# Moving the second layer's modulation weight loads onto a staging ring of their own, with the schedule, tap rows and buffers rearranged around it

A Trainium2 kernel in raw Bass, reviewed for correctness before it was run.

## The reference

~~~python
import math
import jax, jax.numpy as jnp
from jax import lax
import numpy as np
D_MODEL = 2048
BATCH = 1
SEQ = 256
DEPTH = 2
EXPAND = 2
W_MIX = EXPAND * D_MODEL
W_CONV = W_MIX // 2
CONV_GROUPS = 16
CONV_WIDTH = 3
N_RET_HEADS = 8
W_RET = W_MIX - W_CONV
RET_DV = W_RET // N_RET_HEADS
RET_DK = RET_DV // 2
W_QK = N_RET_HEADS * RET_DK
RET_CHUNK = 128
ROPE_THETA = 10000.0
NORM_EPS = 1e-6
W_IN_SPLITS = (W_CONV, W_CONV, W_CONV, W_CONV, W_QK, W_QK, W_RET, W_RET)
W_IN_TOTAL = sum(W_IN_SPLITS)
kernel_name = "hybrid_shortconv_retention_parallel_heads"
def _rmsnorm(x, gain):
    xf = x.astype(jnp.float32)
    y = xf * lax.rsqrt(jnp.mean(xf * xf, axis=-1, keepdims=True) + NORM_EPS)
    return (y * gain.astype(jnp.float32)).astype(x.dtype)
def _rope(t, positions):
    half = t.shape[-1] // 2
    inv_freq = ROPE_THETA ** (-jnp.arange(half, dtype=jnp.float32) / half)
    ang = positions.astype(jnp.float32)[..., None] * inv_freq
    cos, sin = jnp.cos(ang)[:, :, None, :], jnp.sin(ang)[:, :, None, :]
    tf = t.astype(jnp.float32)
    t1, t2 = tf[..., :half], tf[..., half:]
    return jnp.concatenate([t1 * cos - t2 * sin, t1 * sin + t2 * cos], axis=-1)
def _causal_short_conv(u, w):
    s = u.shape[1]
    up = jnp.pad(u, ((0, 0), (CONV_WIDTH - 1, 0), (0, 0)))
    return sum(w[k] * up[:, k:k + s] for k in range(CONV_WIDTH))
def _retention_chunkwise(q, k, v):
    b, s, h, dk = q.shape
    dv = v.shape[-1]
    n = s // RET_CHUNK
    log_gamma = jnp.log(1.0 - 2.0 ** (-5.0 - jnp.arange(h, dtype=jnp.float32)))
    idx = jnp.arange(RET_CHUNK, dtype=jnp.float32)
    diff = idx[:, None] - idx[None, :]
    decay_in = jnp.where(diff[None] >= 0,
                         jnp.exp(jnp.maximum(diff, 0.0)[None] * log_gamma[:, None, None]), 0.0)
    zeta = jnp.exp((RET_CHUNK - 1 - idx)[:, None] * log_gamma[None])
    xi = jnp.exp((idx + 1.0)[:, None] * log_gamma[None])
    gamma_chunk = jnp.exp(RET_CHUNK * log_gamma)
    qc = q.reshape(b, n, RET_CHUNK, h, dk)
    kc = k.reshape(b, n, RET_CHUNK, h, dk)
    vc = v.reshape(b, n, RET_CHUNK, h, dv)
    scores = jnp.einsum('bnihd,bnjhd->bnhij', qc, kc) * decay_in[None, None]
    inner = jnp.einsum('bnhij,bnjhe->bnihe', scores, vc)
    kv = jnp.einsum('bnjhd,bnjhe->bnhde', kc * zeta[None, None, :, :, None], vc)
    def step(state, kv_i):
        return gamma_chunk[None, :, None, None] * state + kv_i, state
    _, states_prev = lax.scan(step, jnp.zeros((b, h, dk, dv), jnp.float32), jnp.moveaxis(kv, 1, 0))
    states_prev = jnp.moveaxis(states_prev, 0, 1)
    cross = jnp.einsum('bnihd,bnhde->bnihe', qc, states_prev) * xi[None, None, :, :, None]
    return (inner + cross).reshape(b, s, h, dv)
def _head_groupnorm(y, gain):
    mu = jnp.mean(y, axis=-1, keepdims=True)
    var = jnp.mean(jnp.square(y - mu), axis=-1, keepdims=True)
    yn = (y - mu) * lax.rsqrt(var + NORM_EPS)
    return yn.reshape(y.shape[0], y.shape[1], -1) * gain.astype(jnp.float32)
def _mixer_layer(x, c, positions, norm_pre, norm_post, w_ada, b_ada, w_in, conv_w, gn_gain, w_out):
    b, s, _ = x.shape
    mod = jax.nn.silu(c) @ w_ada + b_ada
    shift, scale, gate = jnp.split(mod, 3, axis=-1)
    h = _rmsnorm(x, norm_pre) * (1.0 + scale[:, None, :]) + shift[:, None, :]
    z = h @ w_in
    offs = list(np.cumsum(W_IN_SPLITS)[:-1])
    gb, gcin, u, g_c, q, k, v, g_r = jnp.split(z, offs, axis=-1)
    y_conv = gb * _causal_short_conv(gcin * u, conv_w)
    y_conv = y_conv * jax.nn.silu(g_c)
    q = _rope(q.reshape(b, s, N_RET_HEADS, RET_DK), positions)
    k = _rope(k.reshape(b, s, N_RET_HEADS, RET_DK), positions) * (RET_DK ** -0.5)
    v = v.reshape(b, s, N_RET_HEADS, RET_DV).astype(jnp.float32)
    ret = _head_groupnorm(_retention_chunkwise(q, k, v), gn_gain).astype(x.dtype)
    y_ret = ret * jax.nn.silu(g_r)
    o = jnp.concatenate([y_conv, y_ret], axis=-1) @ w_out
    return x + gate[:, None, :] * _rmsnorm(o, norm_post)
def setup_inputs(seed: int = 0) -> dict:
    key = jax.random.key(seed)
    ks = jax.random.split(key, 12)
    f32 = jnp.float32
    x = jax.random.normal(ks[0], (BATCH, SEQ, D_MODEL), f32)
    c = jax.random.normal(ks[1], (BATCH, D_MODEL), f32)
    offset = jax.random.randint(ks[2], (BATCH, 1), 0, 1024, dtype=jnp.int32)
    positions = jnp.arange(SEQ, dtype=jnp.int32)[None, :] + offset
    norm_pre = 1.0 + 0.05 * jax.random.normal(ks[3], (DEPTH, D_MODEL), f32)
    norm_post = 1.0 + 0.05 * jax.random.normal(ks[4], (DEPTH, D_MODEL), f32)
    w_ada = 0.1 * D_MODEL ** -0.5 * jax.random.normal(ks[5], (DEPTH, D_MODEL, 3 * D_MODEL), f32)
    b_ada = 0.01 * jax.random.normal(ks[6], (DEPTH, 3 * D_MODEL), f32)
    w_in = D_MODEL ** -0.5 * jax.random.normal(ks[7], (DEPTH, D_MODEL, W_IN_TOTAL), f32)
    conv_w = CONV_WIDTH ** -0.5 * jax.random.normal(ks[8], (DEPTH, CONV_WIDTH, W_CONV), f32)
    gn_gain = 1.0 + 0.05 * jax.random.normal(ks[9], (DEPTH, W_RET), f32)
    w_out = W_MIX ** -0.5 * jax.random.normal(ks[10], (DEPTH, W_MIX, D_MODEL), f32)
    return {"x": x, "c": c, "positions": positions, "norm_pre": norm_pre, "norm_post": norm_post,
            "w_ada": w_ada, "b_ada": b_ada, "w_in": w_in, "conv_w": conv_w,
            "gn_gain": gn_gain, "w_out": w_out}
def reference(x, c, positions, norm_pre, norm_post, w_ada, b_ada, w_in, conv_w, gn_gain, w_out):
    for l in range(DEPTH):
        x = _mixer_layer(x, c, positions, norm_pre[l], norm_post[l], w_ada[l], b_ada[l],
                         w_in[l], conv_w[l], gn_gain[l], w_out[l])
    return x
_drawn_inputs = setup_inputs
def setup_inputs(seed=0):
    import zlib
    import numpy as np
    out = dict(_drawn_inputs(seed))
    spreads = {}
    factors = {'norm_pre': 6.423, 'norm_post': 8.0, 'b_ada': 3.971, 'gn_gain': 200.0}
    for name, (base, spread) in spreads.items():
        noise = np.random.default_rng([zlib.crc32(name.encode()), seed]).standard_normal(out[name].shape)
        drawn = base * np.exp(spread * noise) if base else spread * noise
        out[name] = __import__('jax').numpy.asarray(drawn.astype(out[name].dtype))
    for name, factor in factors.items():
        out[name] = (out[name] * factor).astype(out[name].dtype)
    return out
~~~

## The kernel before

This version passed the check below.

Parts that the change does not touch are left out, as marked.

~~~python
import math
from collections import namedtuple
from contextlib import ExitStack
from itertools import chain
import numpy as np
import concourse.bass as bass
from concourse import mybir
F32 = mybir.dt.float32
F32R = mybir.dt.float32r
I32 = mybir.dt.int32
ALU = mybir.AluOpType
ACT = mybir.ActivationFunctionType
P = 128
D = 2048
S = 256
LAYERS = 2
KT = D // P
NT = S // P
W_CONV = 2048
HEADS = 8
DK, DV = 128, 256
HALF = DK // 2
W_QK = HEADS * DK
CONV_K = 3
EPS = 1e-6
COL_GB, COL_GC, COL_U, COL_G = 0, W_CONV, 2 * W_CONV, 3 * W_CONV
COL_Q = 4 * W_CONV
COL_V = COL_Q + 2 * W_QK
COL_GR = COL_V + HEADS * DV
BLK = 512
TILES = BLK // P
CK = 4
GROUPS = KT // CK
TURNS = 4
NB = D // BLK
OUT_CH = 2 * D // (CK * P)
SLOTS = 4
RING = 4
COL = 32
QK, VV, GR, GC, UU, GG, GB = range(7)
BLOCKS = 7
BLOCK_COL = {VV: COL_V, GR: COL_GR, GC: COL_GC, UU: COL_U, GG: COL_G, GB: COL_GB}
OUT_ORDER = (0, 1, 2, 4, 5, 6, 7, 3)
PRM_B, PRM_PRE, PRM_GN, PRM_C, PRM_CW = 0, 96, 128, 160, 176
PRM = 272
FRONT_GROUPS = ((0, 2), (2, 2), (4, 4), (8, 4), (12, 4))
LAST_GROUP = len(FRONT_GROUPS) - 1
EARLY, EARLY_AFTER = (QK, VV, GR), 1
# ... lines 49 to 71 left out
CH = chunk_table()
AT_IN = {(c.l, c.j, c.b, c.g): n for n, c in enumerate(CH) if not c.out}
AT_OUT = {(c.l, c.j, c.g): n for n, c in enumerate(CH) if c.out}
FRONT = len(FRONT_GROUPS) * BLOCKS + len(EARLY)
HALVES = [sum(c.halves for c in CH[:n]) for n in range(len(CH) + 1)]
SPILL = 2
PART_NO, FIN_NO = {}, {}
# ... lines 79 to 83 left out
NEXT = AT_IN[1, 0, 0, 0]
BY_TILES = [(AT_OUT[l, NB - 1, OUT_CH - 2], AT_OUT[l, NB - 1, OUT_CH - 1]) for l in range(LAYERS)] + [(NEXT, NEXT + 1)]
IN_RING = [(n, h) for n, c in enumerate(CH) if n != NEXT for h in range(c.halves)]
RING_NO = {nh: u for u, nh in enumerate(IN_RING)}
UNITS = [(0, g, half, None) for g in range(GROUPS) for half in range(2)]
UNITS += [(1, g, None, i) for i in range(NT) for g in range(2)]
UNITS += [(1, g, half, None) for g in range(2, GROUPS) for half in range(2)]
UNIT = {u: k for k, u in enumerate(UNITS)}
COLUMNS = [(0, g, None) for g in range(len(FRONT_GROUPS))]
COLUMNS += [(1, g, i) for i in range(NT) for g in range(3)] + [(1, 3, None)]
COLUMN = {u: k for k, u in enumerate(COLUMNS)}
COLUMN[1, 2, None] = COLUMN[1, 2, NT - 1]
FRONT_CHUNKS = [(2 * g + part, kc) for g, (_, tiles) in enumerate(FRONT_GROUPS) for part in range(2)
                for kc in range(tiles)]
FRONT_FIRST = 2 * FRONT_GROUPS[0][1]
FRONT_BLOCKS = 2 * len(FRONT_GROUPS)
FRONT_VECTOR = {k: () for k in range(6)}
FRONT_VECTOR.update({6: (1, 3), 7: (1,), 8: (1, 3), 9: (1,)})
FRONT_LOAD = {2: 2, 4: 2, 7: 2, 9: 2, 11: 2, 14: 2, 15: 1, 16: 1, 17: 1, 18: 1, 19: 2, 20: 2,
              22: 1, 23: 1, 24: 1, 25: 1, 26: 2, 27: 2}
FRONT_USE = {1: ((2, 0), (2, 1)), 3: ((3, 0), (3, 1)), 7: ((4, 0), (4, 1)), 9: ((4, 2), (4, 3)),
# ... lines 105 to 109 left out
FRONT_ROW = {2: 2, 4: 3, 10: 4, 15: 5, 20: 6, 21: 7, 27: 8, 28: 9}
FRONT_SUM = FRONT_ROW
FRONT_MOD = {3: 2, 5: 3, 11: 4, 16: 5, 21: 6, 22: 7, 28: 8, 29: 9}
FRONT_H = {6: 1, 16: 2, 23: 3, 30: 4}
Steps_at = namedtuple("Steps_at", "rope radd trq qkt v scores p inner stats sgr yn mult tr yrhi yrlo"
                      " gcopy cu back tap sg gate ymul trg yhi ylo")
USUAL = Steps_at(rope=5, radd=6, trq=6, qkt=8, v=9, scores=7, p=9, inner=9, stats=11, sgr=13, yn=13, mult=14,
                 tr=14, yrhi=16, yrlo=17, gcopy=17, cu=21, back=22, tap=(22, 24, 25), sg=25, gate=29,
                 ymul=30, trg=30, yhi=32, ylo=33)
FIRST = Steps_at(rope=2, radd=3, trq=4, qkt=6, v=3, scores=6, p=8, inner=9, stats=11, sgr=7, yn=13, mult=13,
                 tr=17, yrhi=19, yrlo=20, gcopy=99, cu=8, back=9, tap=(11, 14, 15), sg=9, gate=10,
                 ymul=17, trg=21, yhi=23, ylo=24)
SECOND = USUAL._replace(gcopy=14, cu=18, back=19, tap=(19, 21, 22), sg=22, gate=26, ymul=27, trg=27, yhi=29, ylo=30)
ALL_TURNS = LAYERS * TURNS
MOST = 112
def base(t):
    return AT_IN[0, 0, 0, LAST_GROUP] if t == 0 else AT_IN[t // TURNS, t % TURNS, 0, 1 if t == 1 else 0]
def steps(t):
    return (FIRST, SECOND)[t] if t < 2 else USUAL
ADA = [(part, g) for g in range(GROUPS) for part in (1, 0)]
ADA_CHUNKS = [[base(t) + s for s in at] for t, at in (
    (1, (11, 12, 15, 16)), (1, (20, 22, 23, 24)), (2, (3, 4, 7, 8)), (2, (12, 15, 16, 17)),
    (2, (20, 21, 23, 26)), (3, (1, 3, 4, 7)), (3, (10, 12, 13, 15)), (3, (18, 20, 21, 23)))]
ADA_SUM = [base(t) + s for t, s in ((1, 18), (1, 24), (2, 10), (2, 18), (2, 27), (3, 8), (3, 16), (3, 24))]
GATE_CHUNKS, GATE_SUM, GATE_AT = (0, 2, 4, 5), 6, 7
def front_loaded(n):
    at = FRONT_FIRST + sum(count for m, count in FRONT_LOAD.items() if m < n)
    return FRONT_CHUNKS[at:at + FRONT_LOAD.get(n, 0)]
def on_vector(k, kc):
    return kc in FRONT_VECTOR[k]
def front_done(k, kc):
    upto = FRONT_CHUNKS[:FRONT_CHUNKS.index((k, kc)) + 1]
    return sum(on_vector(*c) == on_vector(k, kc) for c in upto)
def front_last(k):
    return max(kc for m, kc in FRONT_CHUNKS if m == k and not on_vector(k, kc))
def load_table():
    table = [("front", k, kc) for k, kc in FRONT_CHUNKS[:FRONT_FIRST]]
    for n, c in enumerate(CH):
        table.append(("w", n, 0))
        for m, at in enumerate(ADA_CHUNKS):
            if n in at:
                table.append(("ada", m, at.index(n)))
        if c.out and c.g in GATE_CHUNKS:
            table.append(("gate", NB * c.l + c.j, GATE_CHUNKS.index(c.g)))
        table += [("front", k, kc) for k, kc in front_loaded(n)]
    return table
LOADS = load_table()
RINGS = {True: [what for what in LOADS if what[0] == "front"], False: [what for what in LOADS if what[0] != "front"]}
PLACE = {what: i for ring in RINGS.values() for i, what in enumerate(ring)}
def stage_values():
    out = {}
    for ring in RINGS.values():
        at = [0] * SLOTS
        for i, (kind, n, kc) in enumerate(ring):
            at[i % SLOTS] += 32 if kind == "w" and not CH[n].out and CH[n].b == QK else 16
            out[kind, n, kc] = at[i % SLOTS]
    return out
STAGED = stage_values()
def build(nc, x, c, positions, norm_pre, norm_post, w_ada, b_ada, w_in, conv_w, gn_gain, w_out,
          consts, decay, out):
    ctx = ExitStack()
    with ctx:
        top = [-(-nc.sbuf_base // 64) * 64]
        def place(name, shape, dt=F32, at=None):
            offset = top[0] if at is None else at
            t = nc.alloc_sbuf_tensor_at(name, shape, dt, offset=offset)
# ... lines 176 to 183 left out
        def sem(name):
            return ctx.enter_context(nc.semaphore(name))
# ... lines 186 to 219 left out
        assert top[0] <= nc.sbuf_usable_end, top
        rows, _ = place("rows", [P, 2, D], F32, at_h)
        og, _ = place("og", [P, NT, D], F32, at_h + 4 * 2 * D)
        part, _ = place("part", [P, BLOCKS, NT, BLK], F32, at_yc)
        next_hi, _ = place("next_hi", [P, 2, 2, BLK], F32R, at_yr)
        next_lo, _ = place("next_lo", [P, 2, 2, BLK], F32R, at_yr + 4 * 4 * BLK)
        front_stage, _ = place("front_stage", [P, SLOTS - 1, CK, BLK], F32, at_yr)
        front_last_stage, _ = place("front_last_stage", [P, CK, BLK], F32, at_h + 4 * 2 * S * 3 * CK)
        early = [place(f"early{i}", [P, NT, BLK], F32, at)[0]
                 for i, at in enumerate((at_yr + 4 * 2 * S * 3 * CK, at_yr + 4 * 2 * S * (3 * CK + 2), at_yc + 4 * 2 * S * (3 * CK + 2)))]
        taps = [place(f"taps{j}", [P, CONV_K, BLK], F32, at_yr + 4 * 2 * S * 4 * (j + 1) + (0 if j else 4 * 2 * S * 4))[0]
                for j in range(TURNS - 1)]
        behind = [place(f"behind{j}", [P, 2, NT, BLK], F32, at_yc + 4 * 2 * S * 4 * j)[0] for j in range(TURNS)]
        behind_0, _ = place("behind_0", [P, 2, NT, BLK], F32, at_yr + 4 * 2 * S * 4)
        c_cols, _ = place("c_cols", [P, KT, COL], F32, at_r4)
        def wide(t):
            return t[:, :, :].rearrange("p a s -> p (a s)")
        def tok(t):
            return wide(t).rearrange("p (i n) -> p i n", i=NT)
        def psum(name):
            return ctx.enter_context(nc.psum_tensor(name, [P, NT, BLK], F32))
        Z = [psum("Z0"), psum("Z1")]
        A, B = psum("A"), psum("B")
        def four(t):
            return t[:, :, :].rearrange("p a (q s) -> p (a q) s", q=2)
        s_par = sem("params_loaded")
        s_x = sem("x_loaded")
        s_pos = sem("positions_loaded")
        s_dec = sem("decay_loaded")
        s_rows = sem("gate_rows_loaded")
        s_stage = [sem(f"stage_loaded{i}") for i in range(SLOTS)]
        s_fstage = [sem(f"front_stage_loaded{i}") for i in range(SLOTS)]
        s_hi = sem("w_hi_done")
        s_lo = sem("w_lo_done")
        s_pe = sem("half_chunks_multiplied")
        s_z = [sem(f"z_free{i}") for i in range(2)]
        s_tp = sem("params_transposed")
        s_prm = sem("params_copied")
        s_ones = sem("ones_set")
        s_cs = sem("c_silu_done")
        s_front = sem("front_chunk_multiplied")
# ... lines 261 to 331 left out
        def block_no(t, b):
            return CH[AT_IN[t // TURNS, t % TURNS, b, GROUPS - 1]].q
        def taken(t, b):
            if t == 0:
                return {QK: (s_zc, 1), GR: (s_sgr, 1), UU: (s_cu, 1), GG: (s_sg, 1), GB: (s_gate, 1)}[b]
# ... lines 337 to 371 left out
            return part[:, GR, :, :] if t == 0 else tok(R2)
        def yn_buf(t):
            return part[:, QK, :, :] if t == 0 else tok(R1)
        def p_buf(t):
            at = part[:, VV, :, :].rearrange("p a s -> p (a s)") if t < 2 else wide(R4)
            return at[:, 0:2 * 3 * P].rearrange("p (h s) -> p h s", h=2)
        def behind_buf(t):
            return behind[t % TURNS] if t else behind_0
        def tap_row(t, k):
            row = taps[t % TURNS][:, k, :] if t % TURNS < TURNS - 1 else v_sb[:, k, :] if k < 2 else acc2[:, :]
            return row.rearrange("p (o f) -> p o f", o=1).broadcast_to([P, NT, BLK])
        def gate_bank(t):
            return four(B if t == 0 else A)
        def w_bufs(n, h):
            if n == NEXT:
                return next_hi[:, h, :, :], next_lo[:, h, :, :]
            u = RING_NO[n, h] % RING
            return w_hi[:, u, :, :], w_lo[:, u, :, :]
        def w_free(n, h):
# ... lines 391 to 403 left out
            return (R1, R3)[g % 2]
        @block.sync
        def _(sp):
            def rows_of(w, kc):
                return w[kc * CK * P:(kc + 1) * CK * P, :].rearrange("(a p) n -> p a n", p=P)
            for i in range(NT):
                sp.dma_start(xt[:, i, :], x[0, i * P:(i + 1) * P, :]).then_inc(s_x, 16)
            for what in LOADS:
                kind, n, kc = what
                ring, i = RINGS[kind == "front"], PLACE[what]
                slot = i % SLOTS
                if i >= SLOTS:
                    was, m, k = ring[i - SLOTS]
                    if was == "w":
                        sp.wait_ge(s_lo, HALVES[m + 1])
                    elif was == "front":
                        sp.wait_ge(s_fv if on_vector(m, k) else s_front, front_done(m, k))
                    else:
                        before = sum(a in ("ada", "gate") for a, _, _ in ring[:i - SLOTS])
                        sp.wait_ge(s_adac, before + 1)
                dst = stage[:, slot, :, :]
                if kind == "front":
                    k0, tiles = FRONT_GROUPS[n // 2]
                    at, rows_ = front_rows_of(n, kc)
                    col = (1 - n % 2) * D + k0 * P
                    src = w_ada[0, at * P:(at + rows_) * P, col:col + tiles * P].rearrange("(a p) n -> p a n", p=P)
                    sp.dma_start(front_tile(n, kc)[0], src).then_inc(s_fstage[slot], 16)
                elif kind == "ada":
                    part_, g = ADA[n]
                    col = part_ * D + g * BLK
                    sp.dma_start(dst, rows_of(w_ada[1, :, :], kc)[:, :, col:col + BLK]).then_inc(s_stage[slot], 16)
                elif kind == "gate":
                    col = 2 * D + (n % NB) * BLK
                    sp.dma_start(dst, rows_of(w_ada[n // NB, :, :], kc)[:, :, col:col + BLK])\
                        .then_inc(s_stage[slot], 16)
                else:
                    ch = CH[n]
                    if ch.out:
                        src = rows_of(w_out[ch.l, :, :], OUT_ORDER[ch.g])[:, :, ch.j * BLK:(ch.j + 1) * BLK]
                        sp.dma_start(dst, src).then_inc(s_stage[slot], 16)
                    else:
                        tiles = 2 * ch.halves
                        src = w_in[ch.l, ch.k0 * P:(ch.k0 + tiles) * P, :].rearrange("(a p) n -> p a n", p=P)
                        if ch.b == QK:
                            for part_ in range(2):
                                col = COL_Q + part_ * W_QK + ch.j * 2 * DK
                                sp.dma_start(dst[:, 0:tiles, part_ * 2 * DK:(part_ + 1) * 2 * DK],
                                             src[:, :, col:col + 2 * DK]).then_inc(s_stage[slot], 16)
                        else:
                            col = BLOCK_COL[ch.b] + ch.j * BLK
                            sp.dma_start(dst[:, 0:tiles, :], src[:, :, col:col + BLK]).then_inc(s_stage[slot], 16)
                    if n == 4:
                        sp.dma_start(dec[:, :, :], decay[0, :, :, :]).then_inc(s_dec, 16)
                    for t in turn_of(n):
                        if n - base(t) == steps(t).p + 6 and t < ALL_TURNS - 1:
                            sp.wait_ge(s_p, t + 1)
                            sp.dma_start(dec[:, :, :], decay[(t + 1) % TURNS, :, :, :]).then_inc(s_dec, 16)
            for i in range(NT):
                for piece in range(2):
                    sp.wait_ge(s_xn, 4 + 2 * i + piece + 1)
                    cols = slice(piece * D // 2, (piece + 1) * D // 2)
                    sp.dma_start(out[0, i * P:(i + 1) * P, cols], xt[:, i, cols]).then_inc(s_out, 16)
            sp.wait_ge(s_out, 16 * 2 * NT)
        @block.scalar
        def _(act):
            N = nc.scalar
            def cast(n, h):
                if h == 0:
                    act.wait_ge(s_stage[slot_of(n)], STAGED["w", n, 0])
                if w_free(n, h):
                    act.wait_ge(s_pe, w_free(n, h))
                N.copy(w_bufs(n, h)[0], stage[:, slot_of(n), 2 * h:2 * h + 2, :]).then_inc(s_hi, 1)
            def h_unit(l, g, half, i):
                group = g if l else max(m for m, (k0, _) in enumerate(FRONT_GROUPS) if k0 <= 4 * g + 2 * half)
                act.wait_ge(s_ga, len(FRONT_GROUPS) * l + group + 1)
                act.wait_ge(s_xt, COLUMN[l, group, i] + 1)
                if GROUPS * l + g >= 2:
                    before = GROUPS * l + g - 2
                    act.wait_ge(s_h, group_units(before // GROUPS, before % GROUPS))
                for t in unit_tiles(half):
                    k = 4 * g + t
# ... lines 485 to 552 left out
            for n, ch in enumerate(CH):
# ... lines 554 to 590 left out
                for t in turn_of(n):
                    at, s = steps(t), n - base(t)
                    if s == at.qkt:
                        act.wait_ge(s_trq, t + 1)
                        if t == 0:
                            act.wait_ge(s_h, group_units(0, GROUPS - 1))
                        else:
                            act.wait_ge(*taken(t - 1, GB))
                        N.copy(R3[:, :, :], four(B)).then_inc(s_qkt, 1)
                    if s == at.v and t > 0:
                        act.wait_ge(*z_done(t, VV))
                        act.wait_ge(s_in, t)
                        if t == TURNS:
                            act.wait_ge(s_cv, t)
                        N.copy(v_sb[:, :, :], z_of(t, VV)).then_inc(taken(t, VV)[0], 1)
                    if s == at.sgr:
                        if t == 0:
                            act.wait_ge(s_fin, fin(GR))
                        else:
                            act.wait_ge(*z_done(t, GR))
                            act.wait_ge(s_rope, t + 1)
                        N.activation(sgr_buf(t), z_of(t, GR), ACT.Silu).then_inc(taken(t, GR)[0], 1)
                    if s == at.yn:
                        act.wait_ge(s_rs, t + 1)
# ... lines 615 to 619 left out
                        ins.then_inc(s_yn, 1)
                    if s == (at.yn if t else 2):
                        if t == 0:
                            act.wait_ge(s_ga, len(FRONT_GROUPS))
                        else:
                            act.wait_ge(s_cv, t)
                        j = t % TURNS
                        for k in range(CONV_K):
                            row = conv_w[t // TURNS, k, j * BLK:(j + 1) * BLK]
                            dst = taps[j][:, k, :] if j < TURNS - 1 else v_sb[:, k, :] if k < 2 else acc2[:, :]
                            act.dma_start(dst, row.partition_broadcast(P)).then_inc(s_taps, 16)
                    if s == at.yrhi:
                        act.wait_ge(s_tr, t + 1)
                        for e in range(TILES):
                            k = 4 * (t % TURNS) + e
                            gain = prm[:, PRM_GN + KT * (t // TURNS) + k:PRM_GN + KT * (t // TURNS) + k + 1]
                            ins = N.activation(YR[:, k, 0:S], four(A)[:, e, :], ACT.Copy, scale=gain)
                        ins.then_inc(s_yrhi, 1)
                    if s == at.gcopy and t > 0:
                        act.wait_ge(*z_done(t, GC))
                        act.wait_ge(s_sc, t + 1)
                        N.copy(gc_buf(t), z_of(t, GC)).then_inc(taken(t, GC)[0], 1)
                    if s == at.back:
                        act.wait_ge(*taken(t, UU))
                        act.wait_ge(s_zero, t + 1)
                        cu, b = cu_buf(t), behind_buf(t)
                        for n_back in (1, 2):
                            to = b[:, n_back - 1, :, :]
                            moved = s_back[n_back - 1]
                            act.dma_start(to[n_back:n_back + MOST, :, :], cu[0:MOST, :, :]).then_inc(moved, 16)
                            act.dma_start(to[n_back + MOST:P, :, :], cu[MOST:P - n_back, :, :]).then_inc(moved, 16)
                            act.dma_start(to[0:n_back, 1, :], cu[P - n_back:P, 0, :]).then_inc(moved, 16)
                    if s == at.sg:
                        if t == 0:
                            act.wait_ge(s_fin, fin(GG))
                        else:
                            act.wait_ge(*z_done(t, GG))
                            act.wait_ge(*taken(t, UU))
                        N.activation(sg_buf(t), z_of(t, GG), ACT.Silu).then_inc(taken(t, GG)[0], 1)
                    if s == at.yhi:
                        act.wait_ge(s_trg, t + 1)
                        N.copy(YC[:, 4 * (t % TURNS):4 * (t % TURNS) + 4, 0:S], gate_bank(t)).then_inc(s_yhi, 1)
            squares(1, NB - 1)
        @block.vector
        def _(dve):
            V = nc.vector
            me = Chain(dve, s_vd)
            def low(n, h):
                hi, lo = w_bufs(n, h)
                dve.wait_ge(s_hi, HALVES[n] + h + 1)
                V.tensor_tensor(lo, stage[:, slot_of(n), 2 * h:2 * h + 2, :], hi.bitcast(F32), ALU.subtract)\
                    .then_inc(s_lo, 1)
            def ada_chunk(what, kc, count):
                i = PLACE[what]
                dve.wait_ge(s_stage[i % SLOTS], STAGED[what])
                if kc == 0:
                    m, g = count // GROUPS, 0
                    dve.wait_ge(s_sum, FRONT_BLOCKS + min(m, len(ADA)))
                    if m > len(ADA):
                        dve.wait_ge(s_gsum, m - len(ADA))
                else:
                    dve.wait_ge(s_adac, count)
                for a in range(CK):
                    k = CK * kc + a
                    w = stage[:, i % SLOTS, a, :]
                    if k == 0:
                        ins = V.tensor_scalar(acc[:, :], w, c_silu[:, k:k + 1], None, ALU.mult)
                    else:
                        ins = V.scalar_tensor_tensor(acc[:, :], w, c_silu[:, k:k + 1], acc[:, :],
                                                     ALU.mult, ALU.add)
                    if a < CK - 1:
                        me.then(ins)
                        me.wait()
                    else:
                        ins.then_inc(s_adac, 1)
            def mods(k, l, part_, k0, tiles, bank):
                dve.wait_ge(s_sum, k + 1)
# ... lines 697 to 708 left out
            def h_split(l, g, half, i=None):
# ... lines 710 to 717 left out
                V.tensor_tensor(H[:, k, hi], tmp, H[:, k, lo].bitcast(F32), ALU.subtract).then_inc(s_h, 1)
            def variance(src, col):
                var = var2[:, col:col + 1]
                me.then(V.tensor_reduce(var, src, mybir.AxisListType.X, ALU.add))
# ... lines 722 to 726 left out
            def gated(l, nb, i):
# ... lines 728 to 731 left out
                V.tensor_tensor(og[:, i, nb * BLK:(nb + 1) * BLK], zz[:, i, :], wide(R1)[:, 0:BLK], ALU.mult)\
                    .then_inc(s_og if i == 0 else z_free(CH[AT_OUT[l, nb, 0]].q)[0], 1)
            def gate_row(l, nb):
                dve.wait_ge(s_rows, 32 * (l + 1))
# ... lines 736 to 828 left out
            for n, ch in enumerate(CH):
                if n:
                    low(n, 0)
                if 0 <= n - SPILL < FRONT and CH[n - SPILL].g > 0:
                    was = CH[n - SPILL]
                    dve.wait_ge(s_pe, HALVES[n - SPILL + 1])
                    if was.g == 1:
                        dve.wait_ge(s_part, PART_NO[0, was.b])
                    else:
                        dve.wait_ge(s_fin, FIN_NO[was.g - 1, was.b])
                    dst = v_sb[:, :, :] if (was.g, was.b) == (LAST_GROUP, VV) else part[:, was.b, :, :]
                    V.tensor_tensor(dst, Z[was.q % 2][:, :, :], part[:, was.b, :, :], ALU.add).then_inc(s_fin, 1)
                for b in EARLY:
                    last = AT_IN[0, 1, b, GROUPS - 1]
# ... lines 843 to 875 left out
                for k, kc in FRONT_USE.get(n, ()):
                    if on_vector(k, kc):
                        front_rows(k, kc)
                if ch.l == 1 and not ch.out and ch.j == 0 and ch.b == QK and ch.g > 1:
                    for half in range(2):
                        h_split(1, ch.g, half)
                for m, at_n in enumerate(ADA_SUM):
                    if n in ADA_CHUNKS[m]:
                        kc = ADA_CHUNKS[m].index(n)
                        ada_chunk(("ada", m, kc), kc, ada_seen)
                        ada_seen += 1
                    if n == at_n + 2:
                        part_, g = ADA[m]
                        mods(FRONT_BLOCKS + m, 1, part_, CK * g, CK, A[:, 0, :])
                        if m % 2:
                            gains(1, CK * g, CK, FRONT_BLOCKS + m + 1)
                if ch.out and ch.g in GATE_CHUNKS:
                    kc = GATE_CHUNKS.index(ch.g)
                    ada_chunk(("gate", NB * ch.l + ch.j, kc), kc, ada_seen)
# ... lines 895 to 900 left out
                for t in turn_of(n):
                    at, s = steps(t), n - base(t)
                    if s == at.rope:
# ... lines 904 to 907 left out
                        if t == 0:
                            dve.wait_ge(s_tab, 1)
                            dve.wait_ge(s_fin, fin(QK))
                            dve.wait_ge(s_h, group_units(0, GROUPS - 1))
                        else:
                            dve.wait_ge(*z_done(t, QK))
                            dve.wait_ge(s_trg if t > 1 else s_trq, t)
                        V.tensor_tensor(r1, z, every[0], ALU.mult)
                        V.tensor_tensor(r2, z, every[1], ALU.mult).then_inc(taken(t, QK)[0], 1)
                    if s == at.radd:
                        r1, r2 = (wide(r).rearrange("p (o e f) -> p o e f", e=2, f=HALF) for r in (R1, R2))
                        dve.wait_ge(*taken(t, QK))
                        V.tensor_tensor(r1[:, :, 0, :], r1[:, :, 0, :], r2[:, :, 1, :], ALU.subtract)
                        V.tensor_tensor(r1[:, :, 1, :], r1[:, :, 1, :], r2[:, :, 0, :], ALU.add).then_inc(s_rope, 1)
# ... lines 922 to 940 left out
                    if s == at.mult:
                        dve.wait_ge(s_yn, t + 1)
                        dve.wait_ge(*taken(t, GR))
                        V.tensor_tensor(yn_buf(t), yn_buf(t), sgr_buf(t), ALU.mult).then_inc(s_mult, 1)
                    if s == at.yrlo:
# ... lines 946 to 962 left out
                    if s == at.gate:
# ... lines 964 to 968 left out
                        dve.wait_ge(*taken(t, GG))
                        V.tensor_tensor(gate_buf(t), z_of(t, GB), sg_buf(t), ALU.mult).then_inc(taken(t, GB)[0], 1)
                    if s == at.ymul:
                        dve.wait_ge(*taken(t, GB))
                        dve.wait_ge(s_cv, t + 1)
                        V.tensor_tensor(tok(R4), gate_buf(t), tok(R4), ALU.mult).then_inc(s_ym, 1)
                    if s == at.ylo:
                        dve.wait_ge(s_yhi, t + 1)
# ... lines 977 to 984 left out
        def _(pool):
            G = nc.gpsimd
# ... lines 987 to 990 left out
            def rstd(k, cols):
                pool.wait_ge(s_var, k)
                G.tensor_tensor(rs2[:, cols], var2[:, cols], mhalf[:, cols], ALU.pow).then_inc(s_pow, 1)
            step(G.memset(mhalf[:, :], -0.5))
            rstd(1, slice(NT, 2 * NT))
            ang, u, m = (wide(R2)[:, i * NT * HALF:(i + 1) * NT * HALF] for i in range(3))
            pool.wait_ge(s_pos, 16 * NT)
            pool.wait_ge(s_par, 16 * 10)
            step(G.tensor_copy(pos_f[:, :], pos_i[:, :]))
            for i in range(NT):
# ... lines 1001 to 1017 left out
            pool.sem_inc(s_ang, 1)
            pool.wait_ge(s_sin, 2)
            half_angle = cos_t[:, :, :]
            step(G.tensor_tensor(half_angle, half_angle, half_angle, ALU.mult))
            step(G.tensor_scalar(half_angle, half_angle, -2.0, 1.0, ALU.mult, ALU.add))
            pool.sem_inc(s_tab, 1)
            def zeros(t):
                for n_back in (1, 2):
                    ins = G.memset(behind_buf(t)[0:n_back, n_back - 1, 0, :], 0.0)
                    if n_back == 1:
                        me.then(ins)
                me.wait()
                ins.then_inc(s_zero, 1)
            pool.wait_ge(s_ga, len(FRONT_GROUPS))
            zeros(0)
            for t in range(ALL_TURNS):
                pool.wait_ge(s_mv, t + 1)
                if t:
                    zeros(t)
                if t:
                    pool.wait_ge(s_yn, t)
                me.then(G.tensor_scalar(rs4[:, :], mv[:, :, 1], EPS, None, ALU.add))
                me.wait()
                me.then(G.tensor_tensor(rs4[:, :], rs4[:, :], mhalf[:, :], ALU.pow))
                me.then(G.tensor_scalar(nb4[:, :], mv[:, :, 0], -1.0, None, ALU.mult))
                me.wait()
                G.tensor_tensor(nb4[:, :], nb4[:, :], rs4[:, :], ALU.mult).then_inc(s_rs, 1)
                if t == TURNS - 1:
                    for i in range(NT):
                        rstd(2 + 2 * i, slice(i, i + 1))
                        rstd(3 + 2 * i, slice(NT + i, NT + i + 1))
            for i in range(NT):
                rstd(6 + i, slice(i, i + 1))
        @block.tensor
        def _(pe):
            T = nc.tensor
            I = ident[:, 0:P]
            def z_wait(n):
# ... lines 1056 to 1059 left out
                if ch.q - 2 < FRONT and was.g == 0:
                    pe.wait_ge(s_part, PART_NO[was.j, was.b])
                elif ch.q - 2 < FRONT:
                    pe.wait_ge(s_fin, FIN_NO[was.g, was.b])
                else:
                    pe.wait_ge(*z_free(ch.q - 2))
# ... lines 1066 to 1133 left out
            def x_columns(l, g, tile=None):
# ... lines 1135 to 1139 left out
                ins.then_inc(s_xt, 1)
            def turned(dst, src):
                for e in range(4):
                    for i in range(NT):
# ... lines 1144 to 1157 left out
            for n, ch in enumerate(CH):
# ... lines 1159 to 1169 left out
                if n not in chain(*BY_TILES):
                    z_wait(n)
                    for h in range(ch.halves):
# ... lines 1173 to 1175 left out
                        if ch.out and ch.j == 0 and h == 0:
                            g = OUT_ORDER[ch.g]
                            pe.wait_ge(s_ylo if g < GROUPS else s_yrlo, TURNS * ch.l + g % GROUPS + 1)
                        pe.wait_ge(s_lo, HALVES[n] + h + 1)
                        for i in range(NT):
# ... lines 1181 to 1189 left out
                    front_sum(FRONT_SUM[n])
                if n == NEXT + 1:
                    pe.wait_ge(s_tmp, group_units(1, 1))
                    x_columns(1, 3)
                for m, at_n in enumerate(ADA_SUM):
                    if n == at_n:
                        pe.wait_ge(s_adac, GROUPS * (m + 1))
                        pe.wait_ge(s_mod, FRONT_BLOCKS + m)
                        t, s = max((t, n - base(t)) for t in turn_of(n))
                        if s < USUAL.scores:
                            pe.wait_ge(s_ylo, t)
                        elif s < USUAL.tr:
                            pe.wait_ge(s_p, t + 1)
                        else:
                            pe.wait_ge(s_yrlo, t + 1)
                        over_partitions(A[:, 0, :])
                if ch.out and ch.g == GATE_SUM:
                    m = NB * ch.l + ch.j
                    pe.wait_ge(s_adac, GROUPS * (len(ADA) + m + 1))
                    pe.wait_ge(s_cv, TURNS * (ch.l + 1))
                    if m:
                        pe.wait_ge(s_gp, m)
                    T.matmul(B[:, 0, :], ones[:, :], acc[:, :], start=True, stop=True).then_inc(s_gsum, 1)
                for t in turn_of(n):
                    at, s = steps(t), n - base(t)
                    if s == at.trq:
                        pe.wait_ge(s_rope, t + 1)
                        if t == 0:
                            pe.wait_ge(s_tmp, group_units(0, GROUPS - 1))
                        else:
                            pe.wait_ge(s_yn, t)
                        if t > 1:
                            pe.wait_ge(s_ylo, t - 1)
                        if t == TURNS:
                            pe.wait_ge(s_tmp, group_units(1, GROUPS - 1))
                        turned(four(B), tok(R1)).then_inc(s_trq, 1)
                    if s == at.scores:
                        pe.wait_ge(s_qkt, t + 1)
                        if t:
                            pe.wait_ge(s_ylo if t > 1 else s_p, t)
                        pe.wait_ge(s_mod, FRONT_BLOCKS + sum(m_at + 2 <= n for m_at in ADA_SUM))
                        for h in range(2):
                            q, k = R3[:, h, :], R3[:, 2 + h, :]
# ... lines 1233 to 1235 left out
                    if s == at.inner:
                        pe.wait_ge(s_p, t + 1)
                        if t == 0:
                            pe.wait_ge(s_fin, fin(VV))
                        else:
                            pe.wait_ge(*taken(t, VV))
                        for h in range(2):
                            v0, v1 = (v_sb[:, i, h * DV:(h + 1) * DV] for i in range(NT))
# ... lines 1244 to 1248 left out
                    if s == at.tr:
                        pe.wait_ge(s_mult, t + 1)
                        pe.wait_ge(s_p, t + 1 if t else 2)
                        pe.wait_ge(s_mod, FRONT_BLOCKS + sum(m_at + 2 <= n for m_at in ADA_SUM))
                        if t == 1:
                            pe.wait_ge(s_yrlo, 1)
                        turned(four(A), yn_buf(t)).then_inc(s_tr, 1)
                    if s == at.trg:
                        pe.wait_ge(s_ym, t + 1)
                        pe.wait_ge(s_yrlo if t else s_yn, t + 1 if t else 2)
                        pe.wait_ge(s_mod, FRONT_BLOCKS + sum(m_at + 2 <= n for m_at in ADA_SUM))
                        turned(gate_bank(t), tok(R4)).then_inc(s_trg, 1)
def constants():
# ... lines 1262 to 1270 left out
_INS = ["x", "c", "positions", "norm_pre", "norm_post", "w_ada", "b_ada", "w_in", "conv_w", "gn_gain", "w_out"]
def kernel(**inputs):
# ... lines 1273 to 1276 left out
    for name in _INS:
        a = np.ascontiguousarray(inputs[name])
        arrays[f"in_{name}"] = a
        args.append(nc.dram_tensor(f"in_{name}", a.shape, mybir.dt.from_np(a.dtype), kind="ExternalInput").ap())
    for name, a in zip(("consts", "decay"), constants()):
        arrays[name] = a
        args.append(nc.dram_tensor(name, a.shape, F32, kind="ExternalInput").ap())
    args.append(nc.dram_tensor("out", (1, S, D), F32, kind="ExternalOutput").ap())
# ... lines 1285 to 1288 left out
~~~

## The change

Seven of layer 1's eight modulation column blocks stop sharing the four-slot `stage` ring with the main weights. They get two slots of their own, `own_stage`, laid over the last four tiles of YC and YR, which are idle until turn 3 fills them. The early partials swap places, turn 2's convolution taps join turn 3's in `v_sb` and `acc2`, and the chunk and sum steps move to suit. The main weight ring can then prefetch further ahead during turns 1 to 3.

~~~diff
--- before.py
+++ after.py
@@ -127,11 +127,21 @@
 def steps(t):
     return (FIRST, SECOND)[t] if t < 2 else USUAL
 ADA = [(part, g) for g in range(GROUPS) for part in (1, 0)]
 ADA_CHUNKS = [[base(t) + s for s in at] for t, at in (
-    (1, (11, 12, 15, 16)), (1, (20, 22, 23, 24)), (2, (3, 4, 7, 8)), (2, (12, 15, 16, 17)),
-    (2, (20, 21, 23, 26)), (3, (1, 3, 4, 7)), (3, (10, 12, 13, 15)), (3, (18, 20, 21, 23)))]
-ADA_SUM = [base(t) + s for t, s in ((1, 18), (1, 24), (2, 10), (2, 18), (2, 27), (3, 8), (3, 16), (3, 24))]
+    (1, (13, 15, 16, 18)), (1, (22, 24, 25, 28)), (2, (7, 8, 10, 11)), (2, (14, 15, 16, 18)),
+    (2, (22, 23, 26, 27)), (3, (2, 3, 4, 7)), (3, (10, 12, 13, 15)), (3, (18, 20, 21, 23)))]
+ADA_SUM = [base(t) + s for t, s in ((1, 20), (2, 5), (2, 12), (2, 20), (3, 0), (3, 8), (3, 16), (3, 24))]
+OWN = [(m, kc) for m in range(len(ADA) - 1) for kc in range(GROUPS)]
+OWN_SLOTS = 2
+def own_before(m, kc):
+    u = OWN.index((m, kc))
+    at = ADA_CHUNKS[m][kc] - 3
+    if u >= OWN_SLOTS:
+        was, k = OWN[u - OWN_SLOTS]
+        at = max(at, ADA_CHUNKS[was][k] + 1)
+    return max(at, base(1) + OWN_FROM[u]) + SLOTS if u < OWN_SLOTS else at + SLOTS
+OWN_FROM = (11, 14)
 GATE_CHUNKS, GATE_SUM, GATE_AT = (0, 2, 4, 5), 6, 7
 def front_loaded(n):
     at = FRONT_FIRST + sum(count for m, count in FRONT_LOAD.items() if m < n)
     return FRONT_CHUNKS[at:at + FRONT_LOAD.get(n, 0)]
@@ -144,26 +154,30 @@
     return max(kc for m, kc in FRONT_CHUNKS if m == k and not on_vector(k, kc))
 def load_table():
     table = [("front", k, kc) for k, kc in FRONT_CHUNKS[:FRONT_FIRST]]
     for n, c in enumerate(CH):
-        table.append(("w", n, 0))
+        table += [("own", m, kc) for m, kc in OWN if own_before(m, kc) == n]
         for m, at in enumerate(ADA_CHUNKS):
-            if n in at:
+            if n in at and (m, at.index(n)) not in OWN:
                 table.append(("ada", m, at.index(n)))
         if c.out and c.g in GATE_CHUNKS:
             table.append(("gate", NB * c.l + c.j, GATE_CHUNKS.index(c.g)))
+        table.append(("w", n, 0))
         table += [("front", k, kc) for k, kc in front_loaded(n)]
     return table
 LOADS = load_table()
-RINGS = {True: [what for what in LOADS if what[0] == "front"], False: [what for what in LOADS if what[0] != "front"]}
+RINGS = {kind: [what for what in LOADS if (what[0] if what[0] in ("front", "own") else "w") == kind]
+         for kind in ("front", "own", "w")}
+RING_SLOTS = {"front": SLOTS, "own": OWN_SLOTS, "w": SLOTS}
 PLACE = {what: i for ring in RINGS.values() for i, what in enumerate(ring)}
 def stage_values():
     out = {}
-    for ring in RINGS.values():
-        at = [0] * SLOTS
+    for ring_kind, ring in RINGS.items():
+        slots = RING_SLOTS[ring_kind]
+        at = [0] * slots
         for i, (kind, n, kc) in enumerate(ring):
-            at[i % SLOTS] += 32 if kind == "w" and not CH[n].out and CH[n].b == QK else 16
-            out[kind, n, kc] = at[i % SLOTS]
+            at[i % slots] += 32 if kind == "w" and not CH[n].out and CH[n].b == QK else 16
+            out[kind, n, kc] = at[i % slots]
     return out
 STAGED = stage_values()
 def build(nc, x, c, positions, norm_pre, norm_post, w_ada, b_ada, w_in, conv_w, gn_gain, w_out,
           consts, decay, out):
@@ -225,11 +239,12 @@
         next_lo, _ = place("next_lo", [P, 2, 2, BLK], F32R, at_yr + 4 * 4 * BLK)
         front_stage, _ = place("front_stage", [P, SLOTS - 1, CK, BLK], F32, at_yr)
         front_last_stage, _ = place("front_last_stage", [P, CK, BLK], F32, at_h + 4 * 2 * S * 3 * CK)
         early = [place(f"early{i}", [P, NT, BLK], F32, at)[0]
-                 for i, at in enumerate((at_yr + 4 * 2 * S * 3 * CK, at_yr + 4 * 2 * S * (3 * CK + 2), at_yc + 4 * 2 * S * (3 * CK + 2)))]
+                 for i, at in enumerate((at_yr + 4 * 2 * S * 3 * CK, at_yc + 4 * 2 * S * (3 * CK + 2), at_yr + 4 * 2 * S * (3 * CK + 2)))]
+        own_stage = [place(f"own_stage{i}", [P, CK, BLK], F32, at + 4 * 2 * S * 3 * CK)[0] for i, at in enumerate((at_yc, at_yr))]
         taps = [place(f"taps{j}", [P, CONV_K, BLK], F32, at_yr + 4 * 2 * S * 4 * (j + 1) + (0 if j else 4 * 2 * S * 4))[0]
-                for j in range(TURNS - 1)]
+                for j in range(TURNS - 2)]
         behind = [place(f"behind{j}", [P, 2, NT, BLK], F32, at_yc + 4 * 2 * S * 4 * j)[0] for j in range(TURNS)]
         behind_0, _ = place("behind_0", [P, 2, NT, BLK], F32, at_yr + 4 * 2 * S * 4)
         c_cols, _ = place("c_cols", [P, KT, COL], F32, at_r4)
         def wide(t):
@@ -247,8 +262,9 @@
         s_pos = sem("positions_loaded")
         s_dec = sem("decay_loaded")
         s_rows = sem("gate_rows_loaded")
         s_stage = [sem(f"stage_loaded{i}") for i in range(SLOTS)]
+        s_own = [sem(f"own_stage_loaded{i}") for i in range(OWN_SLOTS)]
         s_fstage = [sem(f"front_stage_loaded{i}") for i in range(SLOTS)]
         s_hi = sem("w_hi_done")
         s_lo = sem("w_lo_done")
         s_pe = sem("half_chunks_multiplied")
@@ -377,9 +393,9 @@
             return at[:, 0:2 * 3 * P].rearrange("p (h s) -> p h s", h=2)
         def behind_buf(t):
             return behind[t % TURNS] if t else behind_0
         def tap_row(t, k):
-            row = taps[t % TURNS][:, k, :] if t % TURNS < TURNS - 1 else v_sb[:, k, :] if k < 2 else acc2[:, :]
+            row = taps[t % TURNS][:, k, :] if t % TURNS < TURNS - 2 else v_sb[:, k, :] if k < 2 else acc2[:, :]
             return row.rearrange("p (o f) -> p o f", o=1).broadcast_to([P, NT, BLK])
         def gate_bank(t):
             return four(B if t == 0 else A)
         def w_bufs(n, h):
@@ -409,30 +425,37 @@
             for i in range(NT):
                 sp.dma_start(xt[:, i, :], x[0, i * P:(i + 1) * P, :]).then_inc(s_x, 16)
             for what in LOADS:
                 kind, n, kc = what
-                ring, i = RINGS[kind == "front"], PLACE[what]
-                slot = i % SLOTS
-                if i >= SLOTS:
-                    was, m, k = ring[i - SLOTS]
+                ring_kind = kind if kind in ("front", "own") else "w"
+                ring, slots, i = RINGS[ring_kind], RING_SLOTS[ring_kind], PLACE[what]
+                slot = i % slots
+                if kind == "own" and i == 0:
+                    sp.wait_ge(*taken(1, VV))
+                    sp.wait_ge(s_ym, 1)
+                if kind == "own" and i == 1:
+                    sp.wait_ge(*taken(1, QK))
+                    sp.wait_ge(*taken(1, GR))
+                if i >= slots:
+                    was, m, k = ring[i - slots]
                     if was == "w":
                         sp.wait_ge(s_lo, HALVES[m + 1])
                     elif was == "front":
                         sp.wait_ge(s_fv if on_vector(m, k) else s_front, front_done(m, k))
                     else:
-                        before = sum(a in ("ada", "gate") for a, _, _ in ring[:i - SLOTS])
-                        sp.wait_ge(s_adac, before + 1)
+                        sp.wait_ge(s_adac, GROUPS * m + k + 1 + (GROUPS * len(ADA) if was == "gate" else 0))
                 dst = stage[:, slot, :, :]
                 if kind == "front":
                     k0, tiles = FRONT_GROUPS[n // 2]
                     at, rows_ = front_rows_of(n, kc)
                     col = (1 - n % 2) * D + k0 * P
                     src = w_ada[0, at * P:(at + rows_) * P, col:col + tiles * P].rearrange("(a p) n -> p a n", p=P)
                     sp.dma_start(front_tile(n, kc)[0], src).then_inc(s_fstage[slot], 16)
-                elif kind == "ada":
+                elif kind in ("ada", "own"):
                     part_, g = ADA[n]
                     col = part_ * D + g * BLK
-                    sp.dma_start(dst, rows_of(w_ada[1, :, :], kc)[:, :, col:col + BLK]).then_inc(s_stage[slot], 16)
+                    to, landed = (own_stage[slot][:, :, :], s_own[slot]) if kind == "own" else (dst, s_stage[slot])
+                    sp.dma_start(to, rows_of(w_ada[1, :, :], kc)[:, :, col:col + BLK]).then_inc(landed, 16)
                 elif kind == "gate":
                     col = 2 * D + (n % NB) * BLK
                     sp.dma_start(dst, rows_of(w_ada[n // NB, :, :], kc)[:, :, col:col + BLK])\
                         .then_inc(s_stage[slot], 16)
@@ -599,9 +622,9 @@
                         N.copy(R3[:, :, :], four(B)).then_inc(s_qkt, 1)
                     if s == at.v and t > 0:
                         act.wait_ge(*z_done(t, VV))
                         act.wait_ge(s_in, t)
-                        if t == TURNS:
+                        if t % TURNS in (0, TURNS - 1):
                             act.wait_ge(s_cv, t)
                         N.copy(v_sb[:, :, :], z_of(t, VV)).then_inc(taken(t, VV)[0], 1)
                     if s == at.sgr:
                         if t == 0:
@@ -625,9 +648,9 @@
                             act.wait_ge(s_cv, t)
                         j = t % TURNS
                         for k in range(CONV_K):
                             row = conv_w[t // TURNS, k, j * BLK:(j + 1) * BLK]
-                            dst = taps[j][:, k, :] if j < TURNS - 1 else v_sb[:, k, :] if k < 2 else acc2[:, :]
+                            dst = taps[j][:, k, :] if j < TURNS - 2 else v_sb[:, k, :] if k < 2 else acc2[:, :]
                             act.dma_start(dst, row.partition_broadcast(P)).then_inc(s_taps, 16)
                     if s == at.yrhi:
                         act.wait_ge(s_tr, t + 1)
                         for e in range(TILES):
@@ -670,9 +693,13 @@
                 V.tensor_tensor(lo, stage[:, slot_of(n), 2 * h:2 * h + 2, :], hi.bitcast(F32), ALU.subtract)\
                     .then_inc(s_lo, 1)
             def ada_chunk(what, kc, count):
                 i = PLACE[what]
-                dve.wait_ge(s_stage[i % SLOTS], STAGED[what])
+                if what[0] == "own":
+                    tile, landed = own_stage[i % OWN_SLOTS][:, :, :], s_own[i % OWN_SLOTS]
+                else:
+                    tile, landed = stage[:, i % SLOTS, :, :], s_stage[i % SLOTS]
+                dve.wait_ge(landed, STAGED[what])
                 if kc == 0:
                     m, g = count // GROUPS, 0
                     dve.wait_ge(s_sum, FRONT_BLOCKS + min(m, len(ADA)))
                     if m > len(ADA):
@@ -680,9 +707,9 @@
                 else:
                     dve.wait_ge(s_adac, count)
                 for a in range(CK):
                     k = CK * kc + a
-                    w = stage[:, i % SLOTS, a, :]
+                    w = tile[:, a, :]
                     if k == 0:
                         ins = V.tensor_scalar(acc[:, :], w, c_silu[:, k:k + 1], None, ALU.mult)
                     else:
                         ins = V.scalar_tensor_tensor(acc[:, :], w, c_silu[:, k:k + 1], acc[:, :],
@@ -881,9 +908,9 @@
                         h_split(1, ch.g, half)
                 for m, at_n in enumerate(ADA_SUM):
                     if n in ADA_CHUNKS[m]:
                         kc = ADA_CHUNKS[m].index(n)
-                        ada_chunk(("ada", m, kc), kc, ada_seen)
+                        ada_chunk(("own" if (m, kc) in OWN else "ada", m, kc), kc, ada_seen)
                         ada_seen += 1
                     if n == at_n + 2:
                         part_, g = ADA[m]
                         mods(FRONT_BLOCKS + m, 1, part_, CK * g, CK, A[:, 0, :])
@@ -1031,9 +1058,9 @@
             pool.wait_ge(s_ga, len(FRONT_GROUPS))
             zeros(0)
             for t in range(ALL_TURNS):
                 pool.wait_ge(s_mv, t + 1)
-                if t:
+                if t and t != TURNS - 1:
                     zeros(t)
                 if t:
                     pool.wait_ge(s_yn, t)
                 me.then(G.tensor_scalar(rs4[:, :], mv[:, :, 1], EPS, None, ALU.add))
@@ -1041,8 +1068,11 @@
                 me.then(G.tensor_tensor(rs4[:, :], rs4[:, :], mhalf[:, :], ALU.pow))
                 me.then(G.tensor_scalar(nb4[:, :], mv[:, :, 0], -1.0, None, ALU.mult))
                 me.wait()
                 G.tensor_tensor(nb4[:, :], nb4[:, :], rs4[:, :], ALU.mult).then_inc(s_rs, 1)
+                if t == TURNS - 1:
+                    pool.wait_ge(s_adac, len(OWN))
+                    zeros(t)
                 if t == TURNS - 1:
                     for i in range(NT):
                         rstd(2 + 2 * i, slice(i, i + 1))
                         rstd(3 + 2 * i, slice(NT + i, NT + i + 1))
@@ -1195,9 +1225,11 @@
                     if n == at_n:
                         pe.wait_ge(s_adac, GROUPS * (m + 1))
                         pe.wait_ge(s_mod, FRONT_BLOCKS + m)
                         t, s = max((t, n - base(t)) for t in turn_of(n))
-                        if s < USUAL.scores:
+                        if s < USUAL.trg - 28:
+                            pe.wait_ge(s_yrlo, t)
+                        elif s < USUAL.scores:
                             pe.wait_ge(s_ylo, t)
                         elif s < USUAL.tr:
                             pe.wait_ge(s_p, t + 1)
                         else:
~~~

## The check

The check is the build for the chip, then a run in the instruction-level simulator with its race detector on. The run must end, and the outputs must be finite and agree with the reference within bounds. The ways it can end:

A. it passes
B. a data race: two accesses to the same memory (SBUF, PSUM or DRAM) that nothing orders, a PSUM bank conflict among them
C. a semaphore race: a wait that different increments can meet, or an increment or clear that is not ordered with a wait and can change what the wait sees
D. deadlock or hang: instructions wait on each other for ever, whether the build finds the cycle, the simulator stops, or the run times out
E. NaN or inf turns up in an output or on the way
F. wrong values: finite, but they differ from the reference by more than the check allows
G. a read of memory that was never written or still holds another tile's data, or an access out of bounds
H. the build refuses the kernel: no space, an operand or instruction that the hardware rules do not allow, or a check of the builder such as low-precision accumulation
I. the chip stops the program with an error

## The review, before the run

Step numbers are worked out from the tables: `base(1)`=38, `base(2)`=63, `base(3)`=91. OWN has 7·4=28 chunks, and even ones use slot 0 (YC tiles 12–15), odd ones slot 1 (YR tiles 12–15).

**First fill of the slots.** Slot 0 covers `part[:, GB]` (tiles 12–13) and the early VV partial (14–15). SP waits `taken(1, VV)` and `s_ym` ≥ 1. Slot 1 covers the early QK and GR partials, and SP waits for both. These waits sit before w(53) and w(56) and need work from iterations 43 to 51 at the latest, so SP cannot block itself.

**Refill.** `GROUPS * m + k + 1`, with `GROUPS * len(ADA)` added for gate entries, is the right `s_adac` count for own, ada and gate entries, because the chunks are consumed in ascending n. Each slot has its own semaphore and only one load in flight. `own_before` puts every refill after the use two back and ahead of its own use. For (6,3), max(103, 104)+4 = 108. No cycle found.

**Main ring.** Putting ada and gate entries before w(n) is safe: a gate chunk is consumed in iteration n and needs only the next ring entry.

**PSUM bank A.** The sums now fall at 58, 68, 75, 83, 91, 99, 107 and 115.
- At 68 PE waits `s_ylo` ≥ 2, and scores(2) at 70 waits for the second `s_mod`.
- At 75 the wait is `s_p` ≥ 3, and tr(2) at 77 waits for `mods`.
- At 91 the new branch (s < 2) waits `s_yrlo` ≥ 3, and trg(2) at 93 counts m=4 because 91+2 ≤ 93.
- `acc` is guarded by `s_sum` before each kc=0.

**Taps in `v_sb`/`acc2` for turns 2 and 6.** Loads follow `s_rs`, so inner has finished. The next v copy waits `s_cv` at t%4 of 0 or 3. Safe.

**Release of slot 0.** `behind[3]` is the YC tail. Pool now waits `s_adac` ≥ `len(OWN)` before `zeros(3)`. The shift DMAs wait `s_zero`, and yhi(3) follows. Ordered, and `s_rs` is signalled first, so the wait does not block turn 3's normalisation.

**Release of slot 1.** This place deserves the least trust. The last own chunk, (6,3), is u=27, slot 1. VectorE reads it at `base(3)+15` = 106 with `w = tile[:, a, :]`. That memory is `YR[:, 12:16, :]`. ScalarE writes `YR[:, k, 0:S]` for k=12..15 in yrhi(3), at `base(3)+16` = 107, and its only wait there is `act.wait_ge(s_tr, t + 1)`.

`s_tr`=4 comes from PE at 105, which waits `s_mult` ≥ 4 (VectorE iteration 105), `s_p` ≥ 4 and `s_mod` ≥ 16 (`mods` at 101). All of these precede the read at 106.

The other path is the weight ring. It holds four halves, so casting chunk 107 needs PE done with 105, hence `low(105, 1)`, also before 106. The +2 spacing of every ScalarE step after its PE step suggests that ScalarE casts chunk n in iteration n. PE's own wait for 28 `s_adac` counts is in the sum at 107, after the transpose that released yrhi. Pool's wait comes after `s_rs` and reaches ScalarE only at step 22.

So nothing visible orders the read of `own_stage1`, or the DMA that filled it, before the ScalarE write. One chunk of distance is timing, not a semaphore. The old taps in this region were protected by the `s_cv` wait at yn; the new tenant has no counterpart.

The reservation is the omitted part of the ScalarE loop. If it casts a chunk ahead and VectorE's second `low` of a chunk follows `ada_chunk`, an indirect order would exist.

**Numerics and shapes.** Accumulation order over kc is unchanged. `own_stage` tiles are [128, 4, 512] fp32, 8 KiB, exactly four YC/YR tiles. No dtype changes.

A 0.24, B 0.62, C 0.02, D 0.04, E 0.01, F 0.03, G 0.02, H 0.01, I 0.01

Forecast: B

## The result

The version failed with a data race.

~~~text
RaceCondition: Single-core race (core 0)
WRITE(YR_51) without proper synchronization with prior op READ(own_stage1_96) which is DVE instruction #535, but this WRITE is only synchronized with DVE instructions through #532.
Prior Instruction I-4053 : DVE TensorScalarPtr wait:S[ada_chunk_added]>=27 out=[dt.float32@acc_64_set:[[512, 128], [1, 512]]] in=[dt.float32@own_stage1_96_set:[[2048, 128], [1, 512]], dt.float32@c_silu_73_set+12:[[16, 128], [1, 1]], dt.float32@acc_64_set:[[512, 128], [1, 512]]] op0=AluOpType.mult reverse0=False op1=AluOpType.add reverse1=False apply_transpose=False is_tensor_scalar_addr=False is_scalar_tensor_tensor=True is_tensor_tensor_scan=False negate_second_output=False  update:S[vector_step]++1
Current Instruction I-1695 : ACT Activation wait:S[heads_transposed]>=4 out=[dt.float32r@YR_51_set+6144:[[8192, 128], [1, 256]]] in=[dt.float32@A_set:[[1024, 128], [1, 256]], 0, dt.float32@prm_69_set+140:[[272, 128], [1, 1]], 0] func=ActivationFunctionType.Copy 
~~~

## The repair

A later version passed the same check. Against the failing version:

~~~diff
--- before.py
+++ after.py
@@ -647,18 +647,20 @@
                         else:
                             act.wait_ge(s_cv, t)
                         j = t % TURNS
                         for k in range(CONV_K):
                             row = conv_w[t // TURNS, k, j * BLK:(j + 1) * BLK]
                             dst = taps[j][:, k, :] if j < TURNS - 2 else v_sb[:, k, :] if k < 2 else acc2[:, :]
                             act.dma_start(dst, row.partition_broadcast(P)).then_inc(s_taps, 16)
                     if s == at.yrhi:
                         act.wait_ge(s_tr, t + 1)
+                        if t == TURNS - 1:
+                            act.wait_ge(s_adac, len(OWN))
                         for e in range(TILES):
                             k = 4 * (t % TURNS) + e
                             gain = prm[:, PRM_GN + KT * (t // TURNS) + k:PRM_GN + KT * (t // TURNS) + k + 1]
                             ins = N.activation(YR[:, k, 0:S], four(A)[:, e, :], ACT.Copy, scale=gain)
                         ins.then_inc(s_yrhi, 1)
                     if s == at.gcopy and t > 0:
                         act.wait_ge(*z_done(t, GC))
                         act.wait_ge(s_sc, t + 1)
                         N.copy(gc_buf(t), z_of(t, GC)).then_inc(taken(t, GC)[0], 1)
~~~

## Why

**The overlap.** `own_stage` places its second tile at `at_yr + 4 * 2 * S * 3 * CK`. With S = 256 and CK = 4 that is 24576 bytes past `at_yr`. The write in the message is to `YR_51_set+6144`, and 6144 fp32 elements are also 24576 bytes. Rows of 8192 elements make 16 tiles of 512, so this is YR tile 12, the first of the four tiles that `own_stage1` covers.

**The two instructions.** The reader waits for `ada_chunk_added` at 27, reads `own_stage1` at its start, and takes `c_silu_73_set+12`. In `ada_chunk`, `k = CK * kc + a` equal to 12 means kc = 3 and a = 0. A count of 27 makes it the twenty-eighth chunk. OWN has 7 · 4 = 28 entries, so this is the last, (6, 3), with index 27, which falls in slot 1. `ADA_CHUNKS` gives it step `base(3)+15`.

The writer waits for `heads_transposed` at 4, which is `act.wait_ge(s_tr, t + 1)` with t = 3. Tile 12 is `k = 4 * (t % TURNS) + e` with e = 0. It runs at `USUAL.yrhi`, step `base(3)+16`.

**Why nothing orders them.** In its branch the ScalarE write waits only for the fourth transpose. TensorE issues that at step 14 (`if s == at.tr`), after waits on `s_mult`, `s_p` and `s_mod`. VectorE raises the fourth `s_mult` at step 14, one iteration before it reads chunk (6, 3) at step 15. So the transpose can be finished, and the write released, while the read is still to come.

The two visible waits that do ask for 28 counts of `s_adac` lie elsewhere. TensorE's is in the sum at `base(3)+16`, after the transpose in its stream. GpSimd's, before `zeros(t)`, follows the increment of `s_rs`, and the first visible ScalarE wait that it reaches is the one on `s_zero` at `at.back`, step 22.

The message agrees: ScalarE is ordered with VectorE only through #532, and the read is #535. Which instruction #532 is cannot be told from the printed lines.

**What the region held before.** The previous version put `taps2` on the first three of these tiles. The ScalarE wait `act.wait_ge(s_cv, t)` at `at.yn` came before yrhi and covered those taps. That wait does not cover the last modulation chunk, which VectorE reads from there in turn 3. GpSimd got a new wait for the YC slot; the YR slot got none.

**The repair.** It adds two lines before the yrhi writes of turn 3: `if t == TURNS - 1:` and `act.wait_ge(s_adac, len(OWN))`. VectorE raises `s_adac` on the last step of each chunk, and every chunk after the first of a block waits for the earlier count. A count of 28 therefore means that all four reads of (6, 3) are complete.

VectorE had itself waited for the DMA semaphore before reading, so the load that filled the slot is covered too. All four writes of the `e` loop come after the wait.

This is a real cure: it adds the missing dependency and does not hide an access from the checker. The repair contains no other lines. That version passed, so the added wait causes no deadlock, and the rest of the change is sound as far as this check tests it.

The evidence does not settle whether values were already wrong in the failing run, because the race ended it first.

## On a chip

It could do harm on a chip: if ScalarE ran ahead, VectorE could add retention output, scaled by `c_silu`, into layer 1's modulation sums in place of some `w_ada` values, giving wrong values with no error. The Trainium skill's architecture page says that engines run in parallel, synchronise only through semaphores, and that unsynchronised access to the same memory is a real hazard. Whether the timing on a chip would ever let the write win was not run.

## The review in hindsight

The forecast was right, and so was the place. The deciding step was to follow the last tenant of `own_stage1` to the next writer of the same bytes: "its only wait there is `act.wait_ge(s_tr, t + 1)`". The review then traced what that semaphore implies, back through `s_mult` to VectorE's previous iteration.

It also tested the routes that might have closed the gap by accident. These were the four-half weight ring, TensorE's own wait for 28 counts, and GpSimd's wait, which reaches ScalarE only at step 22. The comparison with the old tenant, whose `s_cv` wait had covered the region, explains why the gap appeared with this change.

The 0.24 kept for a pass rested on ScalarE and VectorE loop lines that are left out, and the review said so. The message confirms that no indirect order came from them. No real flaw in the reasoning about the ScalarE write shows.

## What to carry to other kernels

When a buffer is laid over memory that another tensor owns, list for each overlaid region the last read by the guest and the first write by the owner, and name the semaphore that the owner's engine waits on. A wait that protected the previous guest need not protect a new one with a different last reader. Where two staging slots are released to different engines, check each release by itself: here GpSimd had a wait for its slot, and ScalarE had none that covered the other. One loop iteration between two engines' accesses is not an order.
